# A change to a kernel

A Trainium2 kernel in raw Bass. Each change is traced through the code before it is run; then its result is given, and at the end why.

## The inputs

From the reference program:

~~~python
D_MODEL = 1024
BATCH = 1
SEQ = 256
DEPTH = 1
GRID_W = 64
WIN_H = 8
WIN_W = 16
NA_HEADS = 8
NA_HEAD_DIM = 64
NA_WIDTH = NA_HEADS * NA_HEAD_DIM
SG_GROUPS = 4
SG_GROUP_DIM = 128
SG_WIDTH = SG_GROUPS * SG_GROUP_DIM
SG_CHUNK = 128
IN_COLS = 3 * NA_WIDTH + 2 * SG_WIDTH + 2 * D_MODEL
PEER_HEADS = 8
PEER_N_KEYS = 128
PEER_N_EXPERTS = PEER_N_KEYS * PEER_N_KEYS
PEER_KEY_DIM = 256
PEER_HALF = PEER_KEY_DIM // 2
PEER_TOPK = 16
PEER_BLOCK = 128
DN_ALPHA = (2 * DEPTH) ** 0.25
DN_BETA = (8 * DEPTH) ** -0.25
LN_EPS = 1e-5
kernel_name = "hybrid_natten_sgu_peer_deepnorm"
_drawn_inputs = setup_inputs
def setup_inputs(seed: int = 0) -> dict:
    key = jax.random.key(seed)
    ks = jax.random.split(key, 20)
    f32 = jnp.float32
    nrm = lambda k, shp, sc: jax.random.normal(k, shp, f32) * sc
    L = DEPTH
    return {
        "x": nrm(ks[0], (BATCH, SEQ, D_MODEL), 1.0),
        "w_in": nrm(ks[1], (L, D_MODEL, IN_COLS), D_MODEL ** -0.5),
        "na_rpb": nrm(ks[2], (L, NA_HEADS, 2 * WIN_H - 1, 2 * WIN_W - 1), 0.1),
        "sg_norm_g": 1.0 + nrm(ks[3], (L, SG_WIDTH), 0.02),
        "sg_norm_b": nrm(ks[4], (L, SG_WIDTH), 0.02),
        "sg_spatial_w": nrm(ks[5], (L, SG_GROUPS, SG_CHUNK, SG_CHUNK), SG_CHUNK ** -0.5),
        "sg_spatial_b": 1.0 + nrm(ks[6], (L, SG_GROUPS, SG_CHUNK), 0.02),
        "w_branch_na": nrm(ks[7], (L, NA_WIDTH, D_MODEL), NA_WIDTH ** -0.5),
        "w_branch_sg": nrm(ks[8], (L, SG_WIDTH, D_MODEL), SG_WIDTH ** -0.5),
        "w_out": nrm(ks[9], (L, D_MODEL, D_MODEL), DN_BETA * D_MODEL ** -0.5),
        "ln1_g": 1.0 + nrm(ks[10], (L, D_MODEL), 0.02),
        "ln1_b": nrm(ks[11], (L, D_MODEL), 0.02),
        "peer_wq": nrm(ks[12], (L, D_MODEL, PEER_HEADS * PEER_KEY_DIM), D_MODEL ** -0.5),
        "peer_subkeys1": nrm(ks[13], (L, PEER_N_KEYS, PEER_HALF), PEER_HALF ** -0.5),
        "peer_subkeys2": nrm(ks[14], (L, PEER_N_KEYS, PEER_HALF), PEER_HALF ** -0.5),
        "peer_u": nrm(ks[15], (L, PEER_N_EXPERTS, D_MODEL), D_MODEL ** -0.5),
        "peer_v": nrm(ks[16], (L, PEER_N_EXPERTS, D_MODEL), DN_BETA),
        "ln2_g": 1.0 + nrm(ks[17], (L, D_MODEL), 0.02),
        "ln2_b": nrm(ks[18], (L, D_MODEL), 0.02),
    }
def setup_inputs(seed=0):
    import zlib
    import numpy as np
    out = dict(_drawn_inputs(seed))
    spreads = {}
    factors = {'na_rpb': 2.869,
     'sg_norm_g': 3.716,
     'sg_norm_b': 3.712,
     'sg_spatial_b': 3.512,
     'ln2_g': 2.87,
     'ln2_b': 2.903}
    for name, (base, spread) in spreads.items():
        noise = np.random.default_rng([zlib.crc32(name.encode()), seed]).standard_normal(out[name].shape)
        drawn = base * np.exp(spread * noise) if base else spread * noise
        out[name] = __import__('jax').numpy.asarray(drawn.astype(out[name].dtype))
    for name, factor in factors.items():
        out[name] = (out[name] * factor).astype(out[name].dtype)
    return out
~~~

## The kernel

This version passes the check below. Parts that the changes do not touch are left out, as marked.

~~~python
import math
import concourse.bass as bass
from concourse import mybir
F32 = mybir.dt.float32
F32R = mybir.dt.float32r
U32 = mybir.dt.uint32
ALU = mybir.AluOpType
ACT = mybir.ActivationFunctionType
AX_X = mybir.AxisListType.X
P = 128
D = 1024
T = 256
TB = T // P
KD = D // P
HEADS, DH = 8, 64
GRID_W, ROWS = 64, T // 64
# ... lines 17 to 20 left out
KW = W5 // P
GROUPS = 4
PH = 8
NK = 128
TOPK = 16
SLOTS = PH * TOPK
ALPHA = 2.0 ** 0.25
EPS = 1e-5
LOWEST = -3.0e38
MASKED = -1.0e30
NB = NK
NPRE = 48
# ... lines 33 to 38 stand in the diff
CHUNKS = ["q", "k", "v", "sv", "su", "ga0", "ga1", "gb0", "gb1", "sg", "na", "o0", "o1", "w0", "w1", "w2", "w3"]
COL0 = {"q": 0, "k": W5, "v": 2 * W5, "su": 3 * W5, "sv": 4 * W5,
        "ga0": 5 * W5, "ga1": 6 * W5, "gb0": 7 * W5, "gb1": 8 * W5}
NHC = 2 * len(CHUNKS)
JOBS = []
for _c, _n in enumerate(CHUNKS):
# ... lines 45 to 48 left out
JOB = {n: j for j, (n, _) in enumerate(JOBS)}
JOB_OF_HC = {h: j for j, (_, hs) in enumerate(JOBS) for h in hs}
LAST_HC = {j: hs[-1] for j, (_, hs) in enumerate(JOBS)}
HC = {n: 2 * c for c, n in enumerate(CHUNKS)}
BIAS_HEADS = ((0, 2), (2, 5), (5, HEADS))
BIAS_RUN = (ROWS - 1) * RPB_W + GRID_W
ATT0 = HC["v"] + 2
MIX0 = HC["sv"] + 5
YSGT0 = MIX0 + 3
OUT_PARTS = [(0, 0, D), (1, 0, D // 2), (1, D // 2, D // 2)]
# ... lines 59 to 67 stand in the diff
def route_cost(heads):
    return 14 * lookup_cost(heads)
def pick_costs(n):
    return sum(PICK_COST[m % 3] for m in range(PICKED, n))
def batch_costs(n):
    return pick_costs(6 * BATCHES[n - 1][3]) + sum(route_cost(b[3] - b[2]) for b in BATCHES[EARLY:n])
ALL_COST = batch_costs(len(BATCHES))
def splits_by(cost):
    return int((NPRE - 2) * cost / ALL_COST + 1e-6)
EXP_AFTER = [min(NPRE, 3 + splits_by(batch_costs(n) + pick_costs(6 * BATCHES[n][3]) - pick_costs(6 * BATCHES[n - 1][3])))
             for n in range(EARLY, len(BATCHES))]
Q = 32
NQ = P // Q
def free(ap, *dims, start=0):
    return bass.AP(ap.tensor, ap.offset + start, [list(ap.ap[0]), *[list(d) for d in dims]])
def hybrid_block(nc, x, w_in, na_rpb, sg_norm_g, sg_norm_b, sg_spatial_w, sg_spatial_b, w_branch_na,
                 w_branch_sg, w_out, ln1_g, ln1_b, peer_wq, peer_subkeys1, peer_subkeys2, peer_u,
                 peer_v, ln2_g, ln2_b, out):
    K1 = 1024
    base = 16512
    def sb(name, shape, at, dt=F32):
        return nc.alloc_sbuf_tensor_at(name, shape, dt, offset=base + int(at))
    ident = sb("ident", [P, P], 0)
    iota = sb("iota", [P, P], 512)
    act_hi = sb("act_hi", [P, KD, T], 1 * K1, F32R)
    act_lo = sb("act_lo", [P, KD, T], 9 * K1, F32R)
    xres = sb("xres", [P, TB, D], 17 * K1)
# ... lines 95 to 97 left out
    qT = sb("qT", [P, KW, T], 89 * K1)
    kT = sb("kT", [P, KW, T], 93 * K1)
# ... lines 100 to 107 left out
    bias = sb("bias", [P, HEADS, TB, T], 121 * K1)
    bias_raw = sb("bias_raw", [P, HEADS, TB, BIAS_RUN], 185 * K1)
    mrg_hi = sb("mrg_hi", [P, KD, T], 121 * K1, F32R)
    mrg_lo = sb("mrg_lo", [P, KD, T], 129 * K1, F32R)
    prob = sb("prob", [P, 2, TB, T], 137 * K1)
    probT = sb("probT", [P, 2, TB, T], 141 * K1)
    yna_hi = sb("yna_hi", [P, KW, T], 145 * K1, F32R)
    yna_lo = sb("yna_lo", [P, KW, T], 149 * K1, F32R)
    ysgT_hi = sb("ysgT_hi", [P, KW, T], 153 * K1, F32R)
    ysgT_lo = sb("ysgT_lo", [P, KW, T], 157 * K1, F32R)
    gates = sb("gates", [P, 2 * KD, T], 161 * K1)
    ln1g = sb("ln1g", [P, D], 177 * K1)
    ln1b = sb("ln1b", [P, D], 181 * K1)
    sk_raw = sb("sk_raw", [P, 2, P], 203 * K1)
    skT = sb("skT", [P, 2, P], 204 * K1)
    pqT = sb("pqT", [P, 2, KW, T], 161 * K1)
    sc = sb("sc", [P, PH, TB, 2, NK], 89 * K1)
    topv = sb("topv", [P, TB, PH, 2, TOPK], 105 * K1)
    topi = sb("topi", [P, TB, PH, 2, TOPK], 107 * K1, U32)
    topf = sb("topf", [P, TB, PH, 2, TOPK], 109 * K1)
    cand = sb("cand", [P, 2, TOPK * TOPK], 111 * K1)
    cand2 = sb("cand2", [P, TOPK * TOPK], 113 * K1)
    sc2 = sb("sc2", [P, NK], 114 * K1)
    cv = sb("cv", [P, TB, PH, TOPK], 115 * K1)
    cpos = sb("cpos", [P, TB, PH, TOPK], 116 * K1, U32)
    chalf = sb("chalf", [P, 2, TB, PH, TOPK], 117 * K1, U32)
    chalff = sb("chalff", [P, 2, TB, PH, TOPK], 119 * K1)
    e1f = sb("e1f", [P, TB, SLOTS], 121 * K1)
    e2f = sb("e2f", [P, TB, SLOTS], 122 * K1)
    ids = sb("ids", [P, TB, SLOTS], 123 * K1)
    eq = sb("eq", [P, MOST_HEADS * TOPK, TOPK], 124 * K1)
    H = sb("H", [P, NK * T], 25 * K1)
    u_raw = sb("u_raw", [P, 4, D], 153 * K1)
# ... lines 141 to 143 left out
    cell = sb("cell", [P, TB, SLOTS], 201 * K1, U32)
    gw = sb("gw", [P, TB, SLOTS], 202 * K1)
    zeros = sb("zeros", [P, ZEROS], 205 * K1)
    v_raw = sb("v_raw", [P, 4, D], 153 * K1)
    v_hi = sb("v_hi", [P, 2, D], 169 * K1, F32R)
    v_lo = sb("v_lo", [P, 2, D], 185 * K1, F32R)
    g_in = sb("g_in", [P, 2, T], 201 * K1)
    hid_hi = sb("hid_hi", [P, 2, T], 203 * K1, F32R)
# ... lines 152 to 158 stand in the diff
    rmax = small[:, 32:36]
    rsum = small[:, 36:40]
    rinv = small[:, 40:44]
    eps = small[:, 44:45]
    bsT = small[:, 48:52]
# ... lines 164 to 173 stand in the diff
        return ps[:, 2 * (j % 2):2 * (j % 2) + 2, :].rearrange("p a b -> p (a b)")
    names = ["x_in0", "x_in1", "rpb_in0", "rpb_in1", "rpb_in2", "ws_in", "bs_in", "sgn_in", "ln1_in", "sk_in", "ln2_in",
             "w_first", "w_in0", "w_in1", "w_hi_done", "w_lo_done", "w_used", "o1_first", "residual", "acc_free0", "acc_free1",
             "pool_done", "mask_done", "ident_ready", "tp_done", "tp_copied", "score_done", "logit_done",
             "max_done", "exp_done", "prob_ready", "probT_done", "probT_copied", "pv_done", "yna_hi_done",
             "yna_lo_done", "mix_done", "sgln_done", "ysg_done", "ysgT_done", "ysgT_hi_done",
# ... lines 180 to 185 stand in the diff
    s = {n: nc.semaphore(n).__enter__() for n in names}
    class Chain:
        def __init__(self, eng, sem):
            self.eng, self.sem, self.n = eng, sem, 0
        def step(self, ins):
            ins.then_inc(self.sem, 1)
            self.n += 1
            return self.n
        def wait(self, n=None):
            self.eng.wait_ge(self.sem, self.n if n is None else n)
    u_dram = peer_u[0]
    v_dram = peer_v[0]
# ... lines 198 to 209 left out
        raw = w_raw[:, c % 2, :]
        if CHUNKS[c] in ("na", "sg"):
            return raw.rearrange("p (k n) -> p k n", k=KW)[:, :, (hc % 2) * W5:(hc % 2 + 1) * W5]
        return raw.rearrange("p (k n) -> p k n", k=KD)[:, (hc % 2) * KW:(hc % 2 + 1) * KW, :]
    blocks = nc.Block()
    block = blocks.__enter__()
# ... lines 216 to 226 stand in the diff
                sp.wait_ge(s["w_lo_done"], 2 * (c - 1))
            dst = w_raw[:, c % 2, :].rearrange("p (k n) -> p k n", k=KW if n in ("na", "sg") else KD)
            if c == 0:
                sp.dma_start(dst[:, 0:KW, :], chunk_source(n)[:, 0:KW, :]).then_inc(s["w_first"], 16)
                for t in range(TB):
                    sp.dma_start(xres[:, t, :], x[0, t * P:(t + 1) * P, :]).then_inc(s[f"x_in{t}"], 16)
                sp.dma_start(dst[:, KW:KD, :], chunk_source(n)[:, KW:KD, :]).then_inc(s["w_in0"], 16)
            else:
                sp.dma_start(dst, chunk_source(n)).then_inc(s[f"w_in{c % 2}"], 16)
            if c == 0:
                sp.dma_start(ws_raw[:], sg_spatial_w[0].rearrange("g p q -> p g q")).then_inc(s["ws_in"], 16)
                sp.dma_start(sk_raw[:, 0, :], peer_subkeys1[0]).then_inc(s["sk_in"], 16)
                sp.dma_start(sk_raw[:, 1, :], peer_subkeys2[0]).then_inc(s["sk_in"], 16)
            if c == 2:
                sp.dma_start(bsT, sg_spatial_b[0].rearrange("g p -> p g"),
                             allow_slow_non_contiguous=True).then_inc(s["bs_in"], 16)
                sp.dma_start(sgn_g[:], sg_norm_g[0:1, :].broadcast_to([P, W5])).then_inc(s["sgn_in"], 16)
                sp.dma_start(sgn_b[:], sg_norm_b[0:1, :].broadcast_to([P, W5])).then_inc(s["sgn_in"], 16)
            for n in range(ZERO_AT.get(c, 0)):
                zero_part(sum(ZERO_AT.get(before, 0) for before in range(c)) + n)
            if c == 5:
                sp.dma_start(ln1g[:], ln1_g[0:1, :].broadcast_to([P, D])).then_inc(s["ln1_in"], 16)
                sp.dma_start(ln1b[:], ln1_b[0:1, :].broadcast_to([P, D])).then_inc(s["ln1_in"], 16)
        def load_u(b, slot):
            sp.dma_start(u_raw[:, slot, :], u_dram[bass.ds(b * P, P), :]).then_inc(s[f"u_in{slot}"], 16)
        def load_u_squares(b, slot):
            rows = u_dram[bass.ds(b * P, P), :].rearrange("(c i) (a m) -> a i c m", c=NQ, a=NQ)
            for a in range(NQ):
                sp.dma_start(u_raw[a * Q:(a + 1) * Q, slot, :].rearrange("p (c m) -> p c m", c=NQ), rows[a]) \
                    .then_inc(s[f"u_in{slot}"], 16)
# ... lines 257 to 263 stand in the diff
        for n in range(2, NPRE):
            sp.wait_ge(s["u_read"], n - 1)
            load_u(block_of(n), n % 2)
        sp.wait_ge(s["u_read"], NPRE - 1)
        load_u(block_of(NPRE), 0)
# ... lines 269 to 280 stand in the diff
            sp.wait_ge(s[f"scattered{t}"], 16 * SLOTS)
        for b in range(2):
# ... lines 283 to 298 stand in the diff
            sp.wait_ge(s["out_ready"], n + 1)
            sp.dma_start(out[0, b * P:(b + 1) * P, c:c + w], xres[:, b, c:c + w]).then_inc(s["stored"], 16)
        sp.wait_ge(s["stored"], 16 * len(OUT_PARTS))
    @block.gpsimd
    def _(pool):
        pool.memset(ident[:], 0.0).then_inc(s["pool_done"], 1)
        pool.wait_ge(s["pool_done"], 1)
        pool.affine_select(out=ident[:], in_=ident[:], compare_op=ALU.not_equal, fill=1.0, base=0,
                           pattern=[[-1, P]], channel_multiplier=1).then_inc(s["ident_ready"], 1)
        pool.wait_ge(s["ident_ready"], 1)
        pool.iota(iota[:], [[1, P]], base=0, channel_multiplier=0,
                  allow_small_or_imprecise_dtypes=True).then_inc(s["ident_ready"], 1)
# ... lines 311 to 319 stand in the diff
            for r in range(ROWS):
                at = (h0 * RPB_H + WIN_H - ROWS + r) * RPB_W + WIN_W - GRID_W
                src = bass.AP(na_rpb.tensor, na_rpb.offset + at,
                              [[1, GRID_W], [RPB_H * RPB_W, h1 - h0], [1, BIAS_RUN]])
                b, p0 = r // 2, GRID_W * (r % 2)
                pool.dma_start(bias_raw[p0:p0 + GRID_W, h0:h1, b, :], src).then_inc(s[f"rpb_in{group}"], 16)
# ... lines 326 to 330 left out
        for g, heads in enumerate(BIAS_HEADS):
            pool.wait_ge(s[f"rpb_in{g}"], 16 * ROWS)
            pairs = (heads[1] - heads[0]) * TB
            for p0 in (0, GRID_W):
                whole = bias[p0:p0 + GRID_W, heads[0]:heads[1]].rearrange("p h b (r c) -> p (h b) r c", c=GRID_W)
                (c1, base1, sign1), (_, base2, sign2) = masks
                for r in range(ROWS):
                    for c0, c, base, sign in ((c1, GRID_W - c1, base1, sign1), (0, c1, base2, sign2)):
                        run = free(bias_raw[p0:p0 + GRID_W, heads[0], 0, :], (BIAS_RUN, pairs), (1, c),
                                   start=r * RPB_W + c0)
                        pool.affine_select(out=whole[:, :, r, c0:c0 + c], in_=run, compare_op=ALU.is_ge, fill=MASKED,
                                           base=base, pattern=[[0, pairs], [sign, c]],
                                           channel_multiplier=sign).then_inc(s["mask_done"], 1)
                        done += 1
                pool.wait_ge(s["mask_done"], done)
                both = bias[p0:p0 + GRID_W, heads[0]:heads[1]] \
                    .rearrange("p h b (r c) -> p (h b r) c", c=GRID_W)[:, :, c1:GRID_W - WIN_W]
                pool.affine_select(out=both, in_=both, compare_op=ALU.is_ge, fill=MASKED, base=base2 + c1 * sign2,
                                   pattern=[[0, pairs * ROWS], [sign2, GRID_W - WIN_W - c1]],
# ... lines 350 to 367 stand in the diff
            for g in range(4):
                act.wait_ge(s["tp_done"], first_tp + g + 1)
                act.activation(act_hi[:, 2 * g:2 * g + 2, :].rearrange("p a b -> p (a b)"), ps[:, 4 + g, :],
                               ACT.Copy).then_inc(s["act_hi_done"], 1)
        def copy_constants():
            act.wait_ge(s["tp_done"], 5)
            act.activation(wsT[:].rearrange("p a b -> p (a b)"), ps[:, 4, :], ACT.Copy).then_inc(s["tp_copied"], 1)
            act.wait_ge(s["tp_done"], 6)
            act.activation(skT[:].rearrange("p a b -> p (a b)"), ps[:, 5, 0:2 * P], ACT.Copy) \
                .then_inc(s["tp_copied"], 1)
        def free_acc(ins, j):
            ins.then_inc(s[f"acc_free{j % 2}"], 1)
        def evacuate(j):
# ... lines 381 to 393 left out
            elif name in ("w0", "w1", "w2", "w3"):
# ... lines 395 to 398 left out
                free_acc(act.activation(pqT[:, i % 2, m0:KW].rearrange("p a b -> p (a b)"), a[:, m0 * T:KW * T],
# ... lines 400 to 406 left out
        def copy_probT(h):
# ... lines 408 to 410 left out
            act.activation(probT[:, h % 2].rearrange("p a b -> p (a b)"), ps[:, 5, :], ACT.Copy) \
                .then_inc(s["probT_copied"], 1)
        def yna_split(pair):
            act.wait_ge(s["pv_done"], 2 * pair + 2)
            act.activation(yna_hi[:, pair, :], ps[:, 6, 0:T], ACT.Copy).then_inc(s["yna_hi_done"], 1)
        def ysg_split(b):
            act.wait_ge(s["ysgT_done"], b + 1)
            act.activation(ysgT_hi[:, 2 * b:2 * b + 2, :].rearrange("p a b -> p (a b)"), ps[:, 7, :],
# ... lines 419 to 427 left out
        def copy_scores(h0, h1):
            act.wait_ge(s["key_scores"], h1)
# ... lines 430 to 436 left out
        def route_exp(n):
            act.wait_ge(s["soft_in"], n + 1)
            t0, t1, h0, h1 = BATCHES[n]
            part = gw[:, t0:t1, h0 * TOPK:h1 * TOPK]
            act.activation(part, part, ACT.Exp).then_inc(s["soft_exp"], 1)
# ... lines 442 to 496 left out
        def round_turned(turned, slot):
            act.wait_ge(s["u_turned"], turned)
# ... lines 499 to 520 left out
        def round_v(slot, place, landed):
            act.wait_ge(s[f"v_in{place}"], landed)
# ... lines 523 to 525 left out
        act.wait_ge(s["route_done"], len(BATCHES))
# ... lines 527 to 534 left out
        with act.Fori(1, NB // BODY) as i:
            for k in range(BODY):
                act.wait_ge(s["y_done"], BODY * i + (k - 1))
# ... lines 538 to 540 left out
    def _(dve):
        ch = Chain(dve, s["dve"])
        def split_act(first_tp, first_hi):
            for g in range(4):
# ... lines 545 to 547 left out
                dve.tensor_tensor(dst, ps[:, 4 + g, :], hi, ALU.subtract).then_inc(s["act_lo_done"], 1)
# ... lines 549 to 554 left out
        def normed(n, src, g, b, dst, done, gb_in, parts):
            dve.wait_ge(gb_in, 32)
            dve.wait_ge(s["ln_var"], TB * (n + 1))
            for t in range(TB):
# ... lines 559 to 564 left out
                for _, c, w in [p for p in parts if p[0] == t]:
                    dve.scalar_tensor_tensor(dst[:, t, c:c + w], dst[:, t, c:c + w], rstd[:, t:t + 1], b[:, c:c + w],
                                             ALU.mult, ALU.add).then_inc(done, 1)
        def logits(h):
            dve.wait_ge(s["score_done"], h + 1)
            dve.wait_ge(s["mask_done"], 2 * (2 * ROWS + 1) * (1 + [g for g, r in enumerate(BIAS_HEADS) if r[0] <= h < r[1]][0]))
            if h >= 2:
                dve.wait_ge(s["probT_done"], h - 1)
            dve.scalar_tensor_tensor(prob[:, h % 2], ps[:, 4, :].rearrange("p (b k) -> p b k", b=TB), DH ** -0.5,
                                     free(bias[:, h, 0, :], (T, TB), (-1, T), start=T - 1),
                                     ALU.mult, ALU.add).then_inc(s["logit_done"], 1)
# ... lines 576 to 579 left out
            dve.tensor_scalar(m, m, -1.0, None, ALU.mult).then_inc(s["max_done"], 1)
        def normalise(h):
# ... lines 582 to 585 left out
            for b in range(TB):
                dve.tensor_scalar(prob[:, h % 2, b, :], prob[:, h % 2, b, :], r[:, b:b + 1], None,
                                  ALU.mult).then_inc(s["prob_ready"], 1)
# ... lines 589 to 592 left out
        def gate_spatial(b):
# ... lines 594 to 596 left out
            for g in range(GROUPS):
                dve.scalar_tensor_tensor(ysg[:, b, g * P:(g + 1) * P], ps[:, 7, g * P:(g + 1) * P],
                                         bsT[:, g:g + 1], su_sb[:, b, g * P:(g + 1) * P],
                                         ALU.add, ALU.mult).then_inc(s["ysg_done"], 1)
        def ysg_split(b):
            dve.wait_ge(s["ysgT_hi_done"], b + 1)
            hi = ysgT_hi[:, 2 * b:2 * b + 2, :].rearrange("p a b -> p (a b)").bitcast(F32)
            dve.tensor_tensor(ysgT_lo[:, 2 * b:2 * b + 2, :].rearrange("p a b -> p (a b)"),
                              ps[:, 7, :], hi, ALU.subtract).then_inc(s["ysgT_lo_done"], 1)
        def merge(j):
# ... lines 607 to 616 left out
            else:
# ... lines 618 to 620 left out
                dve.tensor_tensor(ga, ga, gb, ALU.add).then_inc(s["merged_sum"], 1)
        def rest_merged(i):
            dve.wait_ge(s["mrg_hi_done"], i + 1)
            hi = mrg_hi[:, 4 * i:4 * i + 4, :].rearrange("p a b -> p (a b)").bitcast(F32)
            dve.scalar_tensor_tensor(mrg_lo[:, 4 * i:4 * i + 4, :].rearrange("p a b -> p (a b)"),
                                     gates[:, 4 * i:4 * i + 4, :].rearrange("p a b -> p (a b)"), 0.5, hi,
                                     ALU.mult, ALU.subtract).then_inc(s["mrg_lo_done"], 1)
        def residual(i):
            j = JOB["o0"] + i
            for t in range(TB):
# ... lines 631 to 635 left out
                ins = dve.scalar_tensor_tensor(cols, cols, ALPHA, acc(j)[:, t * W5:(t + 1) * W5], ALU.mult, ALU.add)
                if t == 0:
                    ins.then_inc(s["residual"], 1)
                    dve.wait_ge(s["residual"], i + 1)
                else:
                    ins.then_inc(s[f"acc_free{j % 2}"], 1)
# ... lines 642 to 652 left out
        def pick(n):
# ... lines 654 to 657 left out
            else:
# ... lines 659 to 661 left out
                b = free(topv[:, t, h, 1, :], (0, TOPK), (1, TOPK))
                ch.step(dve.tensor_tensor(c.rearrange("p (a b) -> p a b", a=TOPK), a, b, ALU.add))
                ch.wait()
                top16(cv[:, t, h, :], cpos[:, t, h, :], c, cand2[:])
        def rest_uT(n, banks, slot):
            dve.wait_ge(s["uT_hi_done"], n + 1)
            dve.tensor_tensor(uT_lo[:, slot].rearrange("p a b -> p (a b)"),
                              ps[:, banks:banks + 2, :].rearrange("p a b -> p (a b)"),
# ... lines 670 to 675 left out
        def route(batch, spent):
            t0, t1, h0, h1 = BATCHES[batch]
            ts, hs = slice(t0, t1), slice(h0, h1)
            heads = h1 - h0
            ks = slice(hs.start * TOPK, hs.stop * TOPK)
            step = lookup_cost(heads) if batch >= EARLY else 0.0
            ch.wait()
            g4 = gw[:, ts, ks].rearrange("p t (h k) -> p t h k", k=TOPK)
            best = free(cv[:, t0, h0, :], (SLOTS, t1 - t0), (TOPK, heads), (0, TOPK))
            dve.tensor_tensor(g4, cv[:, ts, hs, :], best, ALU.subtract).then_inc(s["soft_in"], 1)
            flat = cpos[:, ts, hs, :].rearrange("p t h k -> p t (h k)")
            ch.step(dve.tensor_scalar(chalf[:, 0, ts, hs, :].rearrange("p t h k -> p t (h k)"), flat, 4, None,
                                      ALU.logical_shift_right))
            ch.step(dve.tensor_scalar(chalf[:, 1, ts, hs, :].rearrange("p t h k -> p t (h k)"), flat, TOPK - 1, None,
                                      ALU.bitwise_and))
            ch.step(dve.tensor_copy(topf[:, ts, hs].rearrange("p t h f k -> p t (h f k)"),
                                    topi[:, ts, hs].rearrange("p t h f k -> p t (h f k)")))
            ch.wait()
            for f in range(2):
                ch.step(dve.tensor_copy(chalff[:, f, ts, hs, :].rearrange("p t h k -> p t (h k)"),
                                        chalf[:, f, ts, hs, :].rearrange("p t h k -> p t (h k)")))
            ch.wait()
            for t in range(t0, t1):
                for f, dst in enumerate((e1f, e2f)):
                    same = eq[:, 0:heads * TOPK]
                    e = same.rearrange("p (h j) a -> p h j a", h=heads)
                    rank = free(chalff[:, f, t, hs.start, :], (1, heads * TOPK), (0, TOPK))
                    ch.wait()
                    ch.step(dve.tensor_tensor(same, rank, free(iota[:, 0:1], (0, heads * TOPK), (1, TOPK)),
                                              ALU.is_equal))
                    keys = free(topf[:, t, hs.start, f, :], (2 * TOPK, heads), (0, TOPK), (1, TOPK))
                    spent = pre_split(spent, step)
                    ch.wait()
                    ch.step(dve.tensor_tensor(e, e, keys, ALU.mult))
                    spent = pre_split(spent, step)
                    ch.wait()
                    ch.step(dve.tensor_reduce(dst[:, t, ks], same, AX_X, ALU.add))
                    spent = pre_split(spent, step)
            ch.wait()
# ... lines 715 to 721 stand in the diff
            total = free(gsum, (PH, t1 - t0), (1, heads), start=t0 * PH + h0)
            inverse = free(ginv, (PH, t1 - t0), (1, heads), start=t0 * PH + h0)
            ch.step(dve.tensor_reduce(total, g4, AX_X, ALU.add))
            ch.wait()
            ch.step(dve.reciprocal(inverse, total))
            ch.wait()
            dve.tensor_tensor(g4, g4, inverse.unsqueeze(3).broadcast_to([P, t1 - t0, heads, TOPK]), ALU.mult) \
                .then_inc(s["route_done"], 1)
            return pre_split(spent, step)
        for hc in range(NHC + 2):
# ... lines 732 to 764 left out
            if hc == HC["w0"]:
                means_and_variances(2)
                normed(1, xres, ln1g, ln1b, xres, s["x1_ready"], s["ln1_in"], [(t, 0, D) for t in range(TB)])
# ... lines 768 to 777 left out
        for batch in range(EARLY, len(BATCHES)):
            for n in range(6 * BATCHES[batch][2], 6 * BATCHES[batch][3]):
# ... lines 780 to 782 left out
        def turn(n, slot, landed):
            dve.wait_ge(s[f"u_in{slot}"], landed)
            dve.wait_ge(s["a_done"], n - 3)
            dve.transpose(uT_raw[:, slot].rearrange("p k (c i) -> p c k i", c=NQ),
                          u_raw[:, slot, :].rearrange("p (c j k) -> p c k j", c=NQ, k=KD)).then_inc(s["u_turned"], 1)
        def rest_turned(n, slot):
            dve.wait_ge(s["uT_hi_done"], n + 1)
            dve.tensor_tensor(uT_lo[:, slot].rearrange("p a b -> p (a b)"),
# ... lines 791 to 833 stand in the diff
                                             ps[:, 2 * t:2 * t + 2, :].rearrange("p a b -> p (a b)"),
                                             ALU.mult, ALU.add))
            ch.wait()
            for q in range(2):
                row_stats(xres, t, q)
# ... lines 839 to 841 left out
    def _(pe):
# ... lines 843 to 845 left out
        def transpose_rows(ready, wait_free):
            for t, g in ((t, g) for t in range(TB) for g in range(4)):
# ... lines 848 to 851 left out
                for k in range(2):
                    ins = pe.transpose(ps[:, 4 + g, k * T + t * P:k * T + (t + 1) * P],
                                       columns(xres[:, t, :], 2 * g + k), ident[:])
                if t == TB - 1:
                    ins.then_inc(s["tp_done"], 1)
        transpose_rows([(s[f"x_in{t}"], 16) for t in range(TB)], lambda: None)
        def transpose_constants():
            pe.wait_ge(s["act_lo_done"], 2)
            pe.wait_ge(s["ws_in"], 16)
            for g in range(GROUPS):
                ins = pe.transpose(ps[:, 4, g * P:(g + 1) * P], ws_raw[:, g, :], ident[:])
            ins.then_inc(s["tp_done"], 1)
            pe.wait_ge(s["sk_in"], 32)
            for f in range(2):
                ins = pe.transpose(ps[:, 5, f * P:(f + 1) * P], sk_raw[:, f, :], ident[:])
            ins.then_inc(s["tp_done"], 1)
        def scores(h):
# ... lines 869 to 874 left out
            for b in range(TB):
                ins = pe.matmul(ps[:, 4, b * T:(b + 1) * T], qT[p0:p0 + DH, h // 2, b * P:(b + 1) * P],
                                kT[p0:p0 + DH, h // 2, :], start=True, stop=True)
            ins.then_inc(s["score_done"], 1)
        def transpose_probs(h):
# ... lines 880 to 882 left out
            for kb in range(TB):
                for b in range(TB):
                    ins = pe.transpose(ps[:, 5, kb * T + b * P:kb * T + (b + 1) * P],
                                       prob[:, h % 2, b, kb * P:(kb + 1) * P], ident[:])
            ins.then_inc(s["probT_done"], 1)
        def times_v(h):
# ... lines 889 to 893 left out
            for kb in range(TB):
                ins = pe.matmul(ps[p0:p0 + DH, 6, 0:T], v_sb[:, kb, h * DH:(h + 1) * DH], probT[:, h % 2, kb, :],
                                start=(kb == 0), stop=(kb == TB - 1))
            ins.then_inc(s["pv_done"], 1)
        def mix(b):
# ... lines 899 to 901 left out
            for g in range(GROUPS):
                ins = pe.matmul(ps[:, 7, g * P:(g + 1) * P], wsT[:, g, :], sv_sb[:, b, g * P:(g + 1) * P],
                                start=True, stop=True)
            ins.then_inc(s["mix_done"], 1)
        def transpose_ysg(b2):
# ... lines 907 to 909 left out
            for k in range(2):
                for t in range(TB):
                    g = 2 * b2 + k
                    ins = pe.transpose(ps[:, 7, k * T + t * P:k * T + (t + 1) * P],
                                       ysg[:, t, g * P:(g + 1) * P], ident[:])
            ins.then_inc(s["ysgT_done"], 1)
        def key_scores(h):
# ... lines 917 to 925 left out
            for t in range(TB):
                for f in range(2):
                    c = (t * 2 + f) * NK
                    ins = pe.matmul(ps[:, 4 + h % 2, c:c + NK], pqT[:, i % 2, 2 * (h % 2) + f, t * P:(t + 1) * P],
                                    skT[:, f, :], start=True, stop=True)
            ins.then_inc(s["key_scores"], 1)
        def transpose_u(landed, slot, banks):
            pe.wait_ge(s[f"u_in{slot}"], landed)
            for k in range(KD):
                ins = pe.transpose(ps[:, banks + k // 4, (k % 4) * P:(k % 4 + 1) * P],
                                   columns(u_raw[:, slot, :], k), ident[:])
            ins.then_inc(s["u_read"], 1)
        for hc in range(NHC + 2):
# ... lines 939 to 943 left out
            if hc < NHC:
# ... lines 945 to 965 left out
                k0 = KW * hcs.index(hc)
# ... lines 967 to 969 left out
                for m in range(TB if natural else 4):
                    for k in range(KW):
                        for part in range(3):
                            ah = (a_hi, a_lo, a_hi)[part]
                            wh = (w_hi, w_hi, w_lo)[part]
                            if natural:
# ... lines 976 to 978 left out
                                opens = first and k == 0 and part == 0
                            else:
# ... lines 981 to 983 left out
                                opens = first and k == 0 and part == 0 and m % 2 == 0
                            ins = pe.matmul(dst, l, r, start=opens, stop=(hc == hcs[-1] and k == KW - 1 and part == 2),
                                            skip_group_check=True)
                    if name == "o1" and hc == hcs[-1] and m == 0:
                        ins.then_inc(s["o1_first"], 1)
                    if name == "w0" and hc == hcs[-1] and m == 1:
                        ins.then_inc(s["pq_first"], 1)
# ... lines 991 to 994 left out
                ins.then_inc(s["w_used"], 1)
# ... lines 996 to 1018 left out
        def expert_inputs(slot, bank):
            for k in range(KD):
                for part in range(3):
                    ins = pe.matmul(ps[:, bank, 0:T], (uT_hi, uT_hi, uT_lo)[part][:, slot, k, :],
                                    (act_hi, act_lo, act_hi)[part][:, k, :],
                                    start=(k == 0 and part == 0), stop=(k == KD - 1 and part == 2))
            ins.then_inc(s["a_done"], 1)
        def pre_four(i, head, last):
            for k in range(4):
                n = 4 * i + k
                pe.wait_ge(s["uT_lo_done"], n + 1)
                if not (last and k == 3):
                    transpose_u(32 * i + 16 * ((k + 2) // 2 + 1), k % 2, 6 - 4 * (k % 2))
                if not (head and k < 2):
                    pe.wait_ge(s["act_done"], n - 1)
                expert_inputs(k, k % 2)
        pre_four(0, True, False)
# ... lines 1036 to 1042 stand in the diff
                pe.wait_ge(s["act_done"], n - 1)
# ... lines 1044 to 1052 stand in the diff
                v = (v_hi, v_hi, v_lo)[part]
                for d in range(2):
                    ins = pe.matmul(ps[:, 2 * t + d, :], h, v[:, slot, d * 512:(d + 1) * 512],
# ... lines 1056 to 1072 stand in the diff
                pe.wait_ge(s["v_lo_done"], 2 * (NB - 1 + slot))
                ins = expert_outputs(slot, t, False, slot == 1)
                if t == TB - 1:
                    ins.then_inc(s["y_done"], 1)
            if t == 0:
                ins.then_inc(s["y_first"], 1)
# ... lines 1079 to 1082 left out
_OUTS = [((1, T, D), "float32")]
def kernel(**inputs):
# ... lines 1085 to 1090 left out
    for name in _INS:
# ... lines 1092 to 1096 left out
        args.append(nc.dram_tensor(f"in_{name}_dram", a.shape, _mybir.dt.from_np(a.dtype), kind="ExternalInput").ap())
    for i, (shape, dtype) in enumerate(_OUTS):
        dt = _mybir.dt.from_np(_np.dtype(dtype))
        args.append(nc.dram_tensor(f"out_{i}_dram", shape, dt, kind="ExternalOutput").ap())
# ... lines 1101 to 1104 left out
~~~

## The check

Each version is built for the chip and then run in the instruction-level simulator with its race detector on. The run must end, and the outputs must be finite and agree with the reference within bounds. A version can fail by a data race, a semaphore race, a deadlock, NaN or inf, wrong values, a read of memory that it has not written, or a refusal by the build. The simulator fills memory that was never written with NaN and refuses most reads of bytes that still belong to an earlier tile.

## Change 1, to the kernel above

~~~diff
--- before.py
+++ after.py
@@ -33,6 +33,10 @@
 GROUP = 4
 ROUNDS = (NB - NPRE) // GROUP
 BODY = 4
+FILLS = 24
+FILL_BLOCK = NB - FILLS
+FILL_ROUNDS = FILLS // GROUP
+FILL_ROUND = ROUNDS - 1 - FILL_ROUNDS
 ZEROS = 512
 ZERO_DMAS = 16
 ZERO_AT = {c: 2 if c in (7, 9, 11, 13) else 1 for c in range(4, 16)}
@@ -59,9 +63,12 @@
 PICKS_AT = {HC["w1"]: [0, 1], HC["w1"] + 1: [2], HC["w2"] + 1: [3, 4], HC["w3"]: [5]}
 ROUTE_AT = {HC["w2"]: 0, HC["w3"] + 1: 1}
 PICKED = 6
-BATCHES = ((0, 1, 0, 1), (1, 2, 0, 1), (0, 2, 1, 2), (0, 2, 2, 4), (0, 2, 4, 8))
+BATCHES = ((0, 1, 0, 1), (1, 2, 0, 1), (0, 2, 1, 2), (0, 2, 2, 4), (0, 2, 4, 6), (0, 2, 6, 8))
 EARLY = len(ROUTE_AT)
-MOST_HEADS = 4
+ORDER = [(0, 0, 0, 16), (1, 0, 0, 16), (0, 1, 0, 16), (1, 1, 0, 8), (0, 2, 0, 16), (1, 1, 8, 16), (0, 3, 0, 16),
+         (1, 2, 0, 8), (0, 4, 0, 16), (1, 2, 8, 16), (0, 5, 0, 16), (1, 3, 0, 8), (0, 6, 0, 16), (1, 3, 8, 16),
+         (0, 7, 0, 16), (1, 4, 0, 16), (1, 5, 0, 16), (1, 6, 0, 16), (1, 7, 0, 16)]
+MOST_HEADS = 2
 PICK_COST = (1.5, 1.5, 3.0)
 def lookup_cost(heads):
     return 0.1 + 0.28 * heads
@@ -152,7 +159,8 @@
     hid_lo = sb("hid_lo", [P, 2, T], 205 * K1, F32R)
     ln2g = sb("ln2g", [P, D], 25 * K1)
     ln2b = sb("ln2b", [P, D], 29 * K1)
-    small = sb("small", [P, 88], 207 * K1)
+    v_fill = [sb("v_fill0", [P, D], 203 * K1), sb("v_fill1", [P, D], 125 * K1)]
+    small = sb("small", [P, 88 + P], 207 * K1)
     stats = small[:, 0:24]
     mv = small[:, 24:28]
     rstd = small[:, 28:30]
@@ -164,10 +172,12 @@
     gsum = small[:, 52:68]
     ginv = small[:, 68:84]
     column = small[:, 84:86]
+    g_fill = [iota[:], small[:, 88:88 + P]]
     ps = nc.psum_tensor("ps", [P, 8, 512], F32).__enter__()
-    weights = nc.dram_tensor("expert_weights", (NB * P, T), F32)
+    weights = nc.dram_tensor("expert_weights", (TB, NB * P, P), F32)
     table = weights.ap()
-    table_cells = table.rearrange("e t -> (e t)").unsqueeze(1)
+    table_flat = table.rearrange("t e c -> (t e c)")
+    table_cells = table_flat.unsqueeze(1)
     def block_of(n):
         return NB - NPRE // 2 + n if n < NPRE // 2 else n - NPRE // 2
     def acc(j):
@@ -180,6 +190,7 @@
              "ysgT_lo_done", "merged_sum", "mrg_hi_done", "mrg_lo_done", "ln_var", "ln_std", "x1_ready",
              "act_hi_done", "act_lo_done", "pq_first", "pqT_first", "key_scores", "sc_copied", "soft_in", "soft_exp", "route_done",
              "zero_set", "zeroed", "scattered0", "scattered1", "g_in0", "g_in1",
+             "v_fill_in0", "v_fill_in1", "g_fill_in0", "g_fill_in1", "fill_hid", "fill_done",
              "u_in0", "u_in1", "u_in2", "u_in3", "v_in0", "v_in1", "v_in2", "v_in3", "u_read", "u_turned", "uT_hi_done", "uT_lo_done", "v_hi_done",
              "v_lo_done", "a_done", "act_done", "hid_done", "hid_m", "hid_h", "y_first", "y_done", "out_ready",
              "stored", "dve"]
@@ -216,11 +227,11 @@
     @block.sync
     def _(sp):
         def zero_part(n):
-            rows = NB * P // ZERO_DMAS
+            cells = NB * P * T // ZERO_DMAS
             if n == 0:
-                sp.wait_ge(s["zero_set"], 2)
-            per = rows * T // P // ZEROS
-            part = table[n * rows:(n + 1) * rows, :].rearrange("(p r k) t -> p r (k t)", p=P, r=per)
+                sp.wait_ge(s["zero_set"], 3)
+            per = cells // P // ZEROS
+            part = table_flat[n * cells:(n + 1) * cells].rearrange("(p r k) -> p r k", p=P, k=ZEROS)
             sp.dma_start(part, zeros[:].unsqueeze(1).broadcast_to([P, per, ZEROS])).then_inc(s["zeroed"], 16)
         for c, n in enumerate(CHUNKS):
             if c >= 2:
@@ -257,7 +268,14 @@
         def load_v(b, slot):
             sp.dma_start(v_raw[:, slot, :], v_dram[bass.ds(b * P, P), :]).then_inc(s[f"v_in{slot}"], 16)
         def load_g(b, slot):
-            sp.dma_start(g_in[:, slot, :], table[bass.ds(b * P, P), :]).then_inc(s[f"g_in{slot}"], 16)
+            sp.dma_start(g_in[:, slot, :].rearrange("p (t c) -> p t c", t=TB),
+                         table[:, bass.ds(b * P, P), :].rearrange("t e c -> e t c")).then_inc(s[f"g_in{slot}"], 16)
+        def load_g_second(b, slot):
+            sp.dma_start(g_in[:, slot, P:T], table[1, bass.ds(b * P, P), :]).then_inc(s[f"g_in{slot}"], 16)
+        def load_fill(f, slot):
+            b = f + FILL_BLOCK
+            sp.dma_start(g_fill[slot], table[0, bass.ds(b * P, P), :]).then_inc(s[f"g_fill_in{slot}"], 16)
+            sp.dma_start(v_fill[slot][:], v_dram[bass.ds(b * P, P), :]).then_inc(s[f"v_fill_in{slot}"], 16)
         sp.wait_ge(s["mrg_lo_done"], 2)
         for n in range(2):
             load_u(block_of(n), n)
@@ -269,12 +287,28 @@
         sp.wait_ge(s["u_read"], NPRE)
         for k in range(1, GROUP):
             load_u_squares(block_of(NPRE + k), k)
-        with sp.Fori(0, ROUNDS - 1) as i:
+        def next_round(i, refill):
             sp.wait_ge(s["u_read"], i + (NPRE + 1))
             load_u(GROUP * i + block_of(NPRE + GROUP), 0)
-            for k in range(1, GROUP):
-                sp.wait_ge(s["u_turned"], (GROUP - 1) * i + k)
-                load_u_squares(GROUP * i + block_of(NPRE + GROUP + k), k)
+            for k in range(GROUP):
+                if k:
+                    sp.wait_ge(s["u_turned"], (GROUP - 1) * i + k)
+                    load_u_squares(GROUP * i + block_of(NPRE + GROUP + k), k)
+                if refill:
+                    f = GROUP * i + (k - GROUP * (FILL_ROUND + 1))
+                    sp.wait_ge(s["fill_done"], f + 1)
+                    load_fill(f + 2, k % 2)
+        with sp.Fori(0, FILL_ROUND) as i:
+            next_round(i, False)
+        sp.wait_ge(s["scattered0"], 16 * SLOTS)
+        for f in range(2):
+            load_fill(f, f)
+        next_round(FILL_ROUND, False)
+        with sp.Fori(FILL_ROUND + 1, ROUNDS - 1) as i:
+            next_round(i, True)
+        for f in range(FILLS - GROUP, FILLS - 2):
+            sp.wait_ge(s["fill_done"], f + 1)
+            load_fill(f + 2, f % 2)
         sp.wait_ge(s["u_read"], NPRE + ROUNDS)
         load_v(0, 0)
         for t in range(TB):
@@ -283,16 +317,25 @@
             load_g(b, b)
         for k in range(1, GROUP):
             sp.wait_ge(s["u_turned"], (GROUP - 1) * (ROUNDS - 1) + k)
-            load_v(k, k)
-        with sp.Fori(0, NB // BODY - 1) as i:
+            load_v(k if k < 3 else FILL_BLOCK, k)
+        def next_inputs(i, g_blocks, v_blocks):
             for k in range(BODY):
                 sp.wait_ge(s["hid_done"], BODY * i + (k + 1))
-                load_g(BODY * i + (k + 2), k % 2)
+                (load_g_second if k == 1 and g_blocks is mixed else load_g)(g_blocks(i, k + 2), k % 2)
                 sp.wait_ge(s["v_lo_done"], 2 * BODY * i + 2 * (k + 1))
-                load_v(BODY * i + (k + 4), k)
+                load_v(v_blocks(i, k + 4), k)
+        def mixed(i, k):
+            return i + FILL_BLOCK if k == 3 else i + (FILL_BLOCK + 1) if k == 7 else 3 * i + (k if k < 4 else k - 1)
+        def whole(i, k):
+            return BODY * i + (k - FILLS)
+        with sp.Fori(0, FILLS - 1) as i:
+            next_inputs(i, mixed, mixed)
+        next_inputs(FILLS - 1, mixed, whole)
+        with sp.Fori(FILLS, NB // BODY - 1) as i:
+            next_inputs(i, whole, whole)
         for k in range(2):
             sp.wait_ge(s["hid_done"], NB - BODY + k + 1)
-            load_g(NB - BODY + k + 2, k)
+            load_g(FILL_BLOCK - BODY + k + 2, k)
         sp.dma_start(ln2g[:], ln2_g[0:1, :].broadcast_to([P, D])).then_inc(s["ln2_in"], 16)
         sp.dma_start(ln2b[:], ln2_b[0:1, :].broadcast_to([P, D])).then_inc(s["ln2_in"], 16)
         for n, (b, c, w) in enumerate(OUT_PARTS):
@@ -311,9 +354,10 @@
         pool.wait_ge(s["ident_ready"], 2)
         pool.memset(eps, EPS).then_inc(s["ident_ready"], 1)
         pool.wait_ge(s["ident_ready"], 3)
-        pool.iota(column, [[P, TB]], base=0, channel_multiplier=1,
-                  allow_small_or_imprecise_dtypes=True).then_inc(s["zero_set"], 1)
-        pool.wait_ge(s["zero_set"], 1)
+        for t in range(TB):
+            pool.iota(column[:, t:t + 1], [[1, 1]], base=t * NB * P * P, channel_multiplier=1,
+                      allow_small_or_imprecise_dtypes=True).then_inc(s["zero_set"], 1)
+            pool.wait_ge(s["zero_set"], t + 1)
         pool.memset(zeros[:], 0.0).then_inc(s["zero_set"], 1)
         def load_bias(group):
             h0, h1 = BIAS_HEADS[group]
@@ -350,18 +394,17 @@
                                    channel_multiplier=sign2).then_inc(s["mask_done"], 1)
                 done += 1
         pool.wait_ge(s["zeroed"], 16 * ZERO_DMAS)
-        for h in range(PH):
-            for t in range(TB):
-                for n, (t0, t1, h0, h1) in enumerate(BATCHES):
-                    if (h, t) == (h0, t0):
-                        pool.wait_ge(s["route_done"], n + 1)
-                if h:
-                    pool.wait_ge(s[f"scattered{t}"], 16 * TOPK * h)
-                for k in range(h * TOPK, (h + 1) * TOPK):
-                    pool.indirect_dma_start(
-                        out=table_cells, out_offset=bass.IndirectOffsetOnAxis(ap=cell[:, t, k:k + 1], axis=0),
-                        in_=gw[:, t, k:k + 1], in_offset=None, compute_op=ALU.add) \
-                        .then_inc(s[f"scattered{t}"], 16)
+        for t, h, k0, k1 in ORDER:
+            for n, (t0, t1, h0, h1) in enumerate(BATCHES):
+                if h == h0 and t == t0 and k0 == 0:
+                    pool.wait_ge(s["route_done"], n + 1)
+            if h and k0 == 0:
+                pool.wait_ge(s[f"scattered{t}"], 16 * TOPK * h)
+            for k in range(h * TOPK + k0, h * TOPK + k1):
+                pool.indirect_dma_start(
+                    out=table_cells, out_offset=bass.IndirectOffsetOnAxis(ap=cell[:, t, k:k + 1], axis=0),
+                    in_=gw[:, t, k:k + 1], in_offset=None, compute_op=ALU.add) \
+                    .then_inc(s[f"scattered{t}"], 16)
     @block.scalar
     def _(act):
         def split_act(n, first_tp):
@@ -715,7 +758,7 @@
             ch.step(dve.scalar_tensor_tensor(ids[:, ts, ks], e1f[:, ts, ks], float(NK), e2f[:, ts, ks], ALU.mult, ALU.add))
             ch.wait()
             for t in range(t0, t1):
-                ch.step(dve.tensor_scalar(cell[:, t, ks], ids[:, t, ks], float(T), column[:, t:t + 1],
+                ch.step(dve.tensor_scalar(cell[:, t, ks], ids[:, t, ks], float(P), column[:, t:t + 1],
                                           ALU.mult, ALU.add))
             spent = pre_split(spent, step)
             dve.wait_ge(s["soft_exp"], batch + 1)
@@ -791,43 +834,66 @@
                               uT_raw[:, slot].rearrange("p a b -> p (a b)"),
                               uT_hi[:, slot].rearrange("p a b -> p (a b)").bitcast(F32), ALU.subtract) \
                 .then_inc(s["uT_lo_done"], 1)
-        with dve.Fori(0, ROUNDS) as i:
+        def fill_hidden(f, slot, landed):
+            dve.wait_ge(s[f"g_fill_in{slot}"], landed)
+            dve.tensor_tensor(g_fill[slot], H[:, bass.ds((f + FILL_BLOCK) * T, P)], g_fill[slot], ALU.mult).then_inc(s["fill_hid"], 1)
+        def main_round(i, first_fills, last_fills):
             n = GROUP * i + NPRE
+            f = GROUP * i - GROUP * FILL_ROUND
+            landed = 32 * i - 32 * FILL_ROUND
             for k in range(1, GROUP):
                 before = 8 * NPRE if k == 1 else 0
+                if k < 3 and first_fills:
+                    fill_hidden(f + (k - 3), (k + 1) % 2, landed)
+                if k == 3 and last_fills:
+                    fill_hidden(f, 0, landed + 16)
                 turn(n + k, k, 16 * NQ * i + (before + 16 * NQ))
                 if k == 1:
                     rest_uT(n, 6, 0)
                 else:
                     rest_turned(n + (k - 1), k - 1)
+            if last_fills:
+                fill_hidden(f + 1, 1, landed + 16)
             rest_turned(n + (GROUP - 1), GROUP - 1)
+        with dve.Fori(0, FILL_ROUND) as i:
+            main_round(i, False, False)
+        main_round(FILL_ROUND, False, True)
+        with dve.Fori(FILL_ROUND + 1, ROUNDS - 1) as i:
+            main_round(i, True, True)
+        main_round(ROUNDS - 1, True, False)
         def rest_v(m, slot, place):
             for d in range(2):
                 dve.wait_ge(s["v_hi_done"], 2 * m + d + 1)
                 dve.tensor_tensor(v_lo[:, slot, d * 512:(d + 1) * 512], v_raw[:, place, d * 512:(d + 1) * 512],
                                   v_hi[:, slot, d * 512:(d + 1) * 512].bitcast(F32),
                                   ALU.subtract).then_inc(s["v_lo_done"], 1)
-        def hidden(m, slot, landed, head):
-            cells = g_in[:, slot, :]
+        def hidden(m, b, slot, landed, head, second):
+            c = P if second else 0
+            cells = g_in[:, slot, c:T]
             dve.wait_ge(s[f"g_in{slot}"], landed)
-            dve.tensor_tensor(cells, H[:, bass.ds(m * T, T)], cells, ALU.mult).then_inc(s["hid_m"], 1)
+            dve.tensor_tensor(cells, H[:, bass.ds(b * T + c, T - c)], cells, ALU.mult).then_inc(s["hid_m"], 1)
             dve.wait_ge(s["hid_m"], m + 1)
             if not head:
                 dve.wait_ge(s["y_done"], m - 1)
-            dve.tensor_copy(hid_hi[:, slot, :], cells).then_inc(s["hid_h"], 1)
+            dve.tensor_copy(hid_hi[:, slot, c:T], cells).then_inc(s["hid_h"], 1)
             dve.wait_ge(s["hid_h"], m + 1)
-            dve.tensor_tensor(hid_lo[:, slot, :], cells, hid_hi[:, slot, :].bitcast(F32),
+            dve.tensor_tensor(hid_lo[:, slot, c:T], cells, hid_hi[:, slot, c:T].bitcast(F32),
                               ALU.subtract).then_inc(s["hid_done"], 1)
+        def mixed_four(i, head):
+            for k in range(BODY):
+                hidden(BODY * i + k, 3 * i + k if k < 3 else i + FILL_BLOCK, k % 2, 32 * i + 16 * (k // 2 + 1),
+                       head and k < 2, k == 3)
+                rest_v(BODY * i + k, k % 2, k)
         dve.wait_ge(s["act_done"], NPRE // 2 + BODY)
-        for m in range(BODY):
-            hidden(m, m % 2, 16 * (m // 2 + 1), m < 2)
-            rest_v(m, m % 2, m)
+        dve.wait_ge(s["fill_done"], FILLS)
+        mixed_four(0, True)
         dve.wait_ge(s["act_done"], NB)
-        with dve.Fori(1, NB // BODY) as i:
+        with dve.Fori(1, FILLS) as i:
+            mixed_four(i, False)
+        with dve.Fori(FILLS, NB // BODY) as i:
             for k in range(BODY):
-                m = BODY * i + k
-                hidden(m, k % 2, 32 * i + 16 * (k // 2 + 1), False)
-                rest_v(m, k % 2, k)
+                hidden(BODY * i + k, BODY * i + (k - FILLS), k % 2, 32 * i + 16 * (k // 2 + 1), False, False)
+                rest_v(BODY * i + k, k % 2, k)
         for t in range(TB):
             dve.wait_ge(*((s["y_first"], 1), (s["y_done"], NB))[t])
             ch.step(dve.scalar_tensor_tensor(xres[:, t, :], xres[:, t, :], ALPHA,
@@ -1036,7 +1102,13 @@
         with pe.Fori(1, NPRE // 4 - 1) as i:
             pre_four(i, False, False)
         pre_four(NPRE // 4 - 1, False, True)
-        def main_four(i, last):
+        def fill(f, slot, landed, opens):
+            pe.wait_ge(s["fill_hid"], f + 1)
+            pe.wait_ge(s[f"v_fill_in{slot}"], landed)
+            for d in range(2):
+                ins = pe.matmul(ps[:, d, :], g_fill[slot], v_fill[slot][:, d * 512:(d + 1) * 512], start=opens, stop=False, skip_group_check=True)
+            ins.then_inc(s["fill_done"], 1)
+        def main_four(i, last, fills, opens=False):
             for k in range(GROUP):
                 n = GROUP * i + (NPRE + k)
                 pe.wait_ge(s["uT_lo_done"], n + 1)
@@ -1044,9 +1116,15 @@
                 expert_inputs(k, 4 + k % 2)
                 if k == 1 and not last:
                     transpose_u(16 * i + (8 * NPRE + 32), 0, 6)
-        with pe.Fori(0, ROUNDS - 1) as i:
-            main_four(i, False)
-        main_four(ROUNDS - 1, True)
+                if fills:
+                    fill(GROUP * i + (k - GROUP * FILL_ROUND), k % 2,
+                         32 * i + (16 * (k // 2 + 1) - 32 * FILL_ROUND), opens and k == 0)
+        with pe.Fori(0, FILL_ROUND) as i:
+            main_four(i, False, False)
+        main_four(FILL_ROUND, False, True, True)
+        with pe.Fori(FILL_ROUND + 1, ROUNDS - 1) as i:
+            main_four(i, False, True)
+        main_four(ROUNDS - 1, True, False)
         def expert_outputs(slot, t, opens, closes):
             for part in range(3):
                 h = (hid_hi, hid_lo, hid_hi)[part][:, slot, t * P:(t + 1) * P]
@@ -1056,17 +1134,21 @@
                                     start=(opens and part == 0), stop=(closes and part == 2),
                                     skip_group_check=True)
             return ins
-        def outputs_of(n, slot, opens=False):
+        def outputs_of(n, slot, second=False, opens=False):
             pe.wait_ge(s["hid_done"], n + 1)
             pe.wait_ge(s["v_lo_done"], 2 * n + 2)
-            for t in range(TB):
-                ins = expert_outputs(slot, t, opens, False)
+            for t in range(1 if second else 0, TB):
+                ins = expert_outputs(slot, t, opens and t == 1, False)
             ins.then_inc(s["y_done"], 1)
-        for m in range(2):
-            outputs_of(m, m, m == 0)
-        with pe.Fori(0, (NB - 4) // 2) as i:
+        def mixed_four(i, opens):
+            for k in range(BODY):
+                outputs_of(BODY * i + k, k % 2, k == 3, opens and k == 0)
+        mixed_four(0, True)
+        with pe.Fori(1, FILLS) as i:
+            mixed_four(i, False)
+        with pe.Fori(BODY * FILLS // 2, (NB - 2) // 2) as i:
             for k in range(2):
-                outputs_of(2 * i + (2 + k), k)
+                outputs_of(2 * i + k, k)
         for t in range(TB):
             for slot in range(2):
                 pe.wait_ge(s["hid_done"], NB - 1 + slot)
~~~

### Trace

1. The diff in order.
- Constants: FILLS=24, FILL_BLOCK=104, FILL_ROUNDS=6, FILL_ROUND=20-1-6=13.
- `BATCHES` becomes six; `ORDER` is new; `MOST_HEADS` is 2, so `eq` shrinks.
- `v_fill` at 203K and 125K; `small` grows to 216 columns; `g_fill` reuses `iota` and `small[:, 88:216]`.
- The table is laid out (t, e, c); six semaphores are added; `zero_part` and `load_g` follow.
- SP: `load_fill`, `next_round`, `next_inputs`.
- Pool: `column` is built by two iotas; scatters follow `ORDER`.
- DVE: `cell` uses `float(P)`; `fill_hidden`, `main_round`, `mixed_four`.
- PE: `fill` into banks 0 and 1; `outputs_of` may skip t=0.

2. Space. `small` ends at 16512 + 207·1024 + 216·4 = 16512 + 211968 + 864 = 229344 bytes. The Trainium skill gives 224 KiB = 229376 active bytes per partition on its SBUF page. It fits, ending 32 bytes below that figure.

3. Table addresses. `column[:, t]` is t·2097152 + p, and `cell` = id·128 + column. The largest value is 4194303, below 2^24, so fp32 is exact. This matches `(TB, NB * P, P)`. `zero_part`: 262144 cells each, per = 262144/128/512 = 4, 16 parts covering everything. `zero_set` reaches 1, 2, then 3 after the memset, and SP waits for 3. Closed.

4. Scatter order. Does each accumulate wait for its predecessors on the same token? At `k0 == 0` the wait is 256·h, exactly what that t has issued: for (1,2,0,8), both halves of (1,1) precede it, giving 32 DMAs = 512. The halves of one head name distinct experts. Route waits: batch 2 at (0,1), 3 at (0,2), 4 at (0,4), 5 at (0,6), each ahead of its t=1 partner. Each t totals 128 scatters, so 2048 is reached.

5. Batches. Picks run 6–11, 12–23, 24–35, 36–47. `eq` needs two heads at most. ALL_COST is 17.32 + 3·33.24 = 117.04, giving EXP_AFTER 7, 19, 32, 45. At its `soft_exp` wait DVE's spent cost maps to about 6, 19, 32, 45 splits; the first pair is the same as under the old five batches (7 and 6), and the later ones have no smaller lead. ACT's consumer of EXP_AFTER is in left-out lines, so nothing more can be taken from it.

6. Overlaps. `H` spans 25K to 153K, block b at 25K + b K, so `v_fill1` (125K–129K) lies on blocks 100–103. Does ACT write these while PE still reads fills? Blocks 100–103 are n=124–127, round 19. Fill 23 is in round 18 after `expert_inputs` of n=123; ACT's write for n=124 needs that block's expert inputs, queued after fill 23. The skill's PSUM page says MATMULs start and complete in program order, so the write follows. `eq` at 124K–126K also overlaps, but SP waits `scattered0` at 2048, which follows all six `route_done`; this also frees `iota`. `v_fill0` (203K–207K) covers `zeros`, `skT` and the later `hid_hi`/`hid_lo`: zeroing precedes scattering, and DVE waits `fill_done` 24 before writing hid. `cell` and `gw` end at 203K. Closed.

7. Reading the t=0 table half while t=1 scatters. Could the two collide? `load_fill` reads `table[0]`, cells below 2097152; t=1 cells are at or above it. Disjoint bytes, and the t=0 writes are complete at 2048.

8. Fill handshake, first trip. SP issues rounds 0–12, then fills 0 and 1, then `next_round(13)`. DVE round 13 issues fill_hidden(0) at k=3, landed 16, after rest_turned(101). PE needs it after expert input 100. Does DVE need anything PE holds behind fill 0? turn(103) needs `a_done` 100, already issued; the u tiles for round 13 came in `next_round(12)`. PE's fill 1 needs DVE's hidden 1, after rest_turned(102); PE has issued expert 101 by then. The ACT body is partly left out, but its PE inputs up to these points precede the fills.

9. Middle trip, i=14. SP waits `u_read` 63, produced by PE at round 13 k=1 before fill 1. It then waits `fill_done` 1 and loads fill 2, needed by DVE round 14 k=1 (f=4, 4+1-3=2, slot 0, landed 32). Only after that does SP wait `u_turned` 43, which DVE gives after hidden 2. Next `fill_done` 2, load 3; DVE hidden 3 at k=2, then `u_turned` 44; `fill_done` 3 from PE round 13 k=2; load 4, landed 48. No cycle. PE's fill 3 waits for hidden 3, which follows rest_uT(104), whose transpose PE made at round 13 k=1.

10. Last trip. i=18 loads up to fill 21; the loop over 20 and 21 loads 22 and 23. DVE round 19: f=24, k=1 gives 22, k=2 gives 23, landed 608-416 = 192 = 12 loads of 16. PE at i=18, k=3: 576+32-416 = 192. Exact, and each reload waits for PE's `fill_done`, so no wait can be met by another increment.

11. H under fills. Blocks 104–127 are n=0–23. DVE's `a_done` wait of at least 98 comes after PE's `act_done` wait near 96, which orders these reads transitively.

12. PSUM. Round inputs use banks 4 and 5, transposes 6 and 7; fills own 0 and 1, opened once per bank at f=0. Could a later start clear them? `opens and t == 1` touches banks 2 and 3 only, and `first_mm` clears only its own bank. Old readers of 0 and 1 finished in the pre phase. t=0 then accumulates with start False. `g_fill` and `v_fill` are both F32 in SBUF with K on partitions and 512 output columns, legal.

13. Mixed blocks. m=4i+k uses 3i+k for k<3 and 104+i for k=3, i=0–23: blocks 0–71, plus t=1 of 104–127. Then 4i+k-24 gives 72–103. Loads: mixed(i,4)=3i+3, (i,5)=3i+4, (i,6)=3i+5, (i,7)=i+105; at i=23 g gets 71, 127 second, 72, 73, and v gets 72–75. The tail loads g 102 and 103. All agree with DVE's H index. For k=3 only columns 128–255 are loaded, multiplied and read by PE, so stale first halves are untouched.

14. Counts in the tail. Each m adds one `hid_done` and one `y_done`. PE covers 0–95, then 2i+k for i=48–62 is 96–125, and the final pair is 126 and 127. The first mixed group waits `act_done` 28, covering blocks 0–2 and 104.

15. Forecast. No fault was found on printed lines. The riskiest new access is `v_fill1` inside H; it is closed by PE's order, fill 23 ahead of `expert_inputs` for n=124. Remaining doubt lies in ACT's left-out use of EXP_AFTER and the tight space. The version is expected to pass.

Verdict before the run: it passes the check (chance of passing: 79 in 100).

### Result

The version passed the check. It also gave the right result on a Trainium2 chip.

## Why change 1 passed

A near version was refused by the build:

~~~text
AssertionError: a register-held lhsT / LDWEIGHTS address is not supported with float32 operands
  line 907, in hybrid_block: @block.tensor
  line 1127, in _: main_four(i, False, True)
  line 1121, in main_four: fill(GROUP * i + (k - GROUP * FILL_ROUND), k % 2,
  line 1109, in fill: ins = pe.matmul(ps[:, d, :], H[:, bass.ds((f + FILL_BLOCK) * T, P)],
~~~

From that version to this one:

~~~diff
--- before.py
+++ after.py
@@ -230,5 +230,5 @@
             cells = NB * P * T // ZERO_DMAS
             if n == 0:
-                sp.wait_ge(s["zero_set"], 2)
+                sp.wait_ge(s["zero_set"], 3)
             per = cells // P // ZEROS
             part = table_flat[n * cells:(n + 1) * cells].rearrange("(p r k) -> p r k", p=P, k=ZEROS)
@@ -355,7 +355,8 @@
         pool.memset(eps, EPS).then_inc(s["ident_ready"], 1)
         pool.wait_ge(s["ident_ready"], 3)
-        pool.iota(column, [[NB * P * P, TB]], base=0, channel_multiplier=1,
-                  allow_small_or_imprecise_dtypes=True).then_inc(s["zero_set"], 1)
-        pool.wait_ge(s["zero_set"], 1)
+        for t in range(TB):
+            pool.iota(column[:, t:t + 1], [[1, 1]], base=t * NB * P * P, channel_multiplier=1,
+                      allow_small_or_imprecise_dtypes=True).then_inc(s["zero_set"], 1)
+            pool.wait_ge(s["zero_set"], t + 1)
         pool.memset(zeros[:], 0.0).then_inc(s["zero_set"], 1)
         def load_bias(group):
@@ -836,6 +837,5 @@
         def fill_hidden(f, slot, landed):
             dve.wait_ge(s[f"g_fill_in{slot}"], landed)
-            cells = H[:, bass.ds((f + FILL_BLOCK) * T, P)]
-            dve.tensor_tensor(cells, cells, g_fill[slot], ALU.mult).then_inc(s["fill_hid"], 1)
+            dve.tensor_tensor(g_fill[slot], H[:, bass.ds((f + FILL_BLOCK) * T, P)], g_fill[slot], ALU.mult).then_inc(s["fill_hid"], 1)
         def main_round(i, first_fills, last_fills):
             n = GROUP * i + NPRE
@@ -1107,6 +1107,5 @@
             pe.wait_ge(s[f"v_fill_in{slot}"], landed)
             for d in range(2):
-                ins = pe.matmul(ps[:, d, :], H[:, bass.ds((f + FILL_BLOCK) * T, P)],
-                                v_fill[slot][:, d * 512:(d + 1) * 512], start=opens, stop=False, skip_group_check=True)
+                ins = pe.matmul(ps[:, d, :], g_fill[slot], v_fill[slot][:, d * 512:(d + 1) * 512], start=opens, stop=False, skip_group_check=True)
             ins.then_inc(s["fill_done"], 1)
         def main_four(i, last, fills, opens=False):
~~~

The place most easily broken is the stationary operand of the added `fill` matmul. The weighted H block must be picked by `f`, which inside `pe.Fori(FILL_ROUND + 1, ROUNDS - 1)` is a register value. The near version passed `H[:, bass.ds((f + FILL_BLOCK) * T, P)]` straight to `pe.matmul` as lhsT. The build stopped at `main_four(i, False, True)`, the call inside that loop: "a register-held lhsT / LDWEIGHTS address is not supported with float32 operands". That rule comes from the message.

Here `fill_hidden` reads H through the register offset on the Vector engine and writes the product to `g_fill[slot]`. PE then reads `g_fill[slot]` and `v_fill[slot]`. `slot` is `k % 2`, a Python integer, so both addresses are fixed, and in PE's `fill` the loop counter remains only in wait values, through `f` for `fill_hid` and through `landed`.

Writing into `g_fill[slot]` makes that buffer input and result at once. It stays right because PE waits `fill_hid` at f + 1, and SP waits `fill_done` at f + 1 before `load_fill(f + 2, ...)` refills the same slot. `fill_done` sits on the last of the fill's two matmuls, which the Trainium skill's PSUM page says complete in program order.

The trace in hindsight. The forecast was right. Steps 8 to 10 decided the handshake: fill 0 at round 13, `u_read` 63 at i=14, and 12 loads of 16 = 192 at the end all recount. Step 6 rightly cleared `v_fill1` over blocks 100 to 103.

Step 12 called the operands legal by dtype, memory and shape, but never tested whether the lhsT address was fixed, the point on which the near version was refused.

Step 5 left ACT's use of `EXP_AFTER` open, and step 8 rested on partly left-out ACT lines. The check's pass settles both for the simulated run, and the tight space of step 2 for the build. The chip run gave the right result.

To carry over. When a change adds a float32 matmul inside a register-counted loop, check that the lhsT address is built only from Python integers. If a Vector instruction stages it into a fixed slot, check that the refill waits for the matmuls that read the slot to complete, here by the increment on the last of them.
